# A change to a kernel

A Trainium2 kernel in Tile. Each change is traced through the code before it is run; then its result is given, and at the end why.

## The inputs

From the reference program:

~~~python
D_MODEL = 2048
BATCH = 1
SEQ = 256
DEPTH = 1
HEAD_DIM = 128
MIXER_HEADS = D_MODEL // 256
BRANCH_WIDTH = MIXER_HEADS * HEAD_DIM
N_BRANCHES = 3
FOX_HEADS = MIXER_HEADS
FOX_HEAD_DIM = HEAD_DIM
FOX_W = FOX_HEADS * FOX_HEAD_DIM
Q_BLOCK = 128
MLA_HEADS = MIXER_HEADS
MLA_Q_RANK = D_MODEL // 4
MLA_KV_RANK = D_MODEL // 4
MLA_NOPE_DIM = 128
MLA_ROPE_DIM = 64
MLA_V_DIM = 128
ROPE_THETA = 10000.0
GDN_HEADS = MIXER_HEADS
GDN_HEAD_DIM = HEAD_DIM
GDN_W = GDN_HEADS * GDN_HEAD_DIM
GDN_CONV = 4
GDN_CHUNK = 64
D_FF = 4 * D_MODEL
EPS = 1e-6
IN_SPLIT_SIZES = (FOX_W, FOX_W, FOX_W, FOX_HEADS,
                  MLA_Q_RANK, MLA_KV_RANK, MLA_ROPE_DIM,
                  3 * GDN_W, GDN_W, GDN_HEADS, GDN_HEADS,
                  N_BRANCHES * D_MODEL)
D_IN = sum(IN_SPLIT_SIZES)
kernel_name = 'hybrid_fox_mla_gdn_gated_parallel_block'
_drawn_inputs = setup_inputs
def setup_inputs(seed: int = 0) -> dict:
    key = jax.random.key(seed)
    ks = jax.random.split(key, 20)
    nrm = lambda k, shape, fan_in: jax.random.normal(k, shape, jnp.float32) * (fan_in ** -0.5)
    gain = lambda k, shape: 1.0 + 0.02 * jax.random.normal(k, shape, jnp.float32)
    dt = jnp.exp(jax.random.uniform(ks[10], (DEPTH, GDN_HEADS), jnp.float32,
                                    minval=math.log(1e-3), maxval=math.log(1e-1)))
    return {
        'x': jax.random.normal(ks[0], (BATCH, SEQ, D_MODEL), jnp.float32),
        'attn_norm': gain(ks[1], (DEPTH, D_MODEL)),
        'w_in': nrm(ks[2], (DEPTH, D_MODEL, D_IN), D_MODEL),
        'fox_fgate_bias': 2.0 + 0.5 * jax.random.normal(ks[3], (DEPTH, FOX_HEADS), jnp.float32),
        'mla_q_norm': gain(ks[4], (DEPTH, MLA_Q_RANK)),
        'mla_kv_norm': gain(ks[5], (DEPTH, MLA_KV_RANK)),
        'w_mla_uq': nrm(ks[6], (DEPTH, MLA_Q_RANK, MLA_HEADS, MLA_NOPE_DIM + MLA_ROPE_DIM), MLA_Q_RANK),
        'w_mla_ukv': nrm(ks[7], (DEPTH, MLA_KV_RANK, MLA_HEADS, MLA_NOPE_DIM + MLA_V_DIM), MLA_KV_RANK),
        'gdn_conv': nrm(ks[8], (DEPTH, GDN_CONV, 3 * GDN_W), GDN_CONV),
        'gdn_a_log': jnp.log(jax.random.uniform(ks[9], (DEPTH, GDN_HEADS), jnp.float32, minval=1.0, maxval=16.0)),
        'gdn_dt_bias': dt + jnp.log(-jnp.expm1(-dt)),
        'gdn_out_norm': gain(ks[11], (DEPTH, GDN_HEAD_DIM)),
        'w_branch': nrm(ks[12], (DEPTH, N_BRANCHES, BRANCH_WIDTH, D_MODEL), BRANCH_WIDTH),
        'w_out': nrm(ks[13], (DEPTH, D_MODEL, D_MODEL), D_MODEL),
        'mlp_norm': gain(ks[14], (DEPTH, D_MODEL)),
        'w_up': nrm(ks[15], (DEPTH, D_MODEL, D_FF), D_MODEL),
        'w_down': nrm(ks[16], (DEPTH, D_FF, D_MODEL), D_FF),
        'final_norm': gain(ks[17], (D_MODEL,)),
    }
def setup_inputs(seed=0):
    import zlib
    import numpy as np
    out = dict(_drawn_inputs(seed))
    spreads = {}
    factors = {'attn_norm': 4.028,
     'mla_q_norm': 24.116,
     'mla_kv_norm': 25.509,
     'gdn_out_norm': 21.669,
     'mlp_norm': 12.03,
     'final_norm': 22.374,
     'fox_fgate_bias': 2.991}
    for name, (base, spread) in spreads.items():
        noise = np.random.default_rng([zlib.crc32(name.encode()), seed]).standard_normal(out[name].shape)
        drawn = base * np.exp(spread * noise) if base else spread * noise
        out[name] = __import__('jax').numpy.asarray(drawn.astype(out[name].dtype))
    for name, factor in factors.items():
        out[name] = (out[name] * factor).astype(out[name].dtype)
    return out
~~~

## The kernel

This version passes the check below.

~~~python
import math
from contextlib import ExitStack
import numpy as np
import concourse.bass as bass
import concourse.tile as tile
from concourse import mybir
from concourse._compat import with_exitstack
F32 = mybir.dt.float32
F32R = mybir.dt.float32r
I32 = mybir.dt.int32
AF = mybir.ActivationFunctionType
ALU = mybir.AluOpType
AX = mybir.AxisListType
P = 128
DM = 2048
S = 256
NH = 8
HD = 128
DFF = 8192
EPS = 1e-6
NEG = -1.0e30
C_FQ, C_FK, C_FV, C_FF = 0, 1024, 2048, 3072
C_CQ, C_CKV, C_KPE = 3080, 3592, 4104
C_GQKV, C_GZ, C_GB, C_GA, C_GATE = 4168, 7240, 8264, 8272, 8280
K_ID, K_U, K_MASK, K_M1, K_M2, K_COS, K_SIN, K_TI = 0, 128, 256, 512, 640, 768, 832, 896
K_W = K_TI + 512
def shape_constants():
    c = np.zeros((P, K_W), np.float32)
    j = np.arange(P)
    c[:, K_ID:K_ID + P] = np.eye(P, dtype=np.float32)
    c[:, K_U:K_U + P] = (j[:, None] <= j[None, :])
    c[:, K_MASK + P:K_MASK + 2 * P] = np.where(j[None, :] > j[:, None], np.float32(-NEG), np.float32(0))
    b = j // 32
    c[:, K_M1:K_M1 + P] = (b[None, :] == b[:, None] + 1) & (b[:, None] % 2 == 0)
    c[:, K_M2:K_M2 + P] = (j[:, None] < 64) & (j[None, :] >= 64)
    inv = np.float32(10000.0) ** (-np.arange(0, 64, 2, dtype=np.float32) / np.float32(64))
    ang = np.arange(S, dtype=np.float32)[:, None] * inv[None, :].astype(np.float32)
    c[:, K_COS:K_COS + 64] = np.cos(ang).astype(np.float32).reshape(2, P, 32).transpose(1, 0, 2).reshape(P, 64)
    c[:, K_SIN:K_SIN + 64] = np.sin(ang).astype(np.float32).reshape(2, P, 32).transpose(1, 0, 2).reshape(P, 64)
    ti = np.zeros((2, 64, 16, 32), np.float32)
    for h in range(2):
        for k in range(16):
            ti[h, :, k, h * 16 + k] = 1.0
    c[:, K_TI:] = ti.reshape(P, 512)
    return c
@with_exitstack
def decoder_kernel(ctx: ExitStack, tc: tile.TileContext, x, attn_norm, w_in, fox_fgate_bias, mla_q_norm,
                   mla_kv_norm, w_mla_uq, w_mla_ukv, gdn_conv, gdn_a_log, gdn_dt_bias, gdn_out_norm,
                   w_branch, w_out, mlp_norm, w_up, w_down, final_norm, consts, out, dbg=None):
    nc = tc.nc
    V, A, PE, G = nc.vector, nc.scalar, nc.tensor, nc.gpsimd
    x, out = x[0], out[0]
    w_in, w_uq, w_ukv = w_in[0], w_mla_uq[0], w_mla_ukv[0]
    def pool(name, bufs, space=None):
        if space is None:
            return ctx.enter_context(tc.tile_pool(name=name, bufs=bufs))
        return ctx.enter_context(tc.tile_pool(name=name, bufs=bufs, space=space))
    cp = pool("cp", 1)
    wp = pool("wp", 4)
    mp = pool("mp", 14)
    tp = pool("tp", 3)
    sp = pool("sp", 1)
    pm = pool("pm", 4, bass.MemoryType.PSUM)
    px = pool("px", 4, bass.MemoryType.PSUM)
    dp = pool("dp", 1, bass.MemoryType.DRAM)
    cnt = [0]
    def nm(s):
        cnt[0] += 1
        return f"{s}_{cnt[0]}"
    def big(s, dt=F32, w=2048):
        return mp.tile([P, 2048], dt, tag="m8", name=nm(s))
    def t2(s="t2", dt=F32):
        return tp.tile([P, 512], dt, tag="t2", name=nm(s), bufs=8)
    def me(s):
        return tp.tile([P, 512], F32, tag="me", name=nm(s), bufs=3)
    def psx(s="px"):
        return px.tile([P, 512], F32, tag="px", name=nm(s))
    def small(shape, s="sm"):
        return sp.tile(shape, F32, tag=nm(s), name=nm(s))
    cst = cp.tile([P, K_W], F32, tag="cst", name="cst")
    nc.sync.dma_start(out=cst[:, 0:P], in_=consts[:, 0:P])
    ident = cst[:, K_ID:K_ID + P]
    U = cst[:, K_U:K_U + P]
    gv = cp.tile([40, P], F32, tag="gv", name="gv")
    for src, r, n in ((attn_norm, 0, 16), (mlp_norm, 16, 16), (mla_q_norm, 32, 4), (mla_kv_norm, 36, 4)):
        nc.gpsimd.dma_start(out=gv[r:r + n, :], in_=src[0].rearrange("(a p) -> a p", p=P))
    xs = [big(f"x{t}") for t in range(2)]
    for q in range(4):
        for t in range(2):
            nc.sync.dma_start(out=xs[t][:, q * 512:(q + 1) * 512], in_=x[t * P:(t + 1) * P, q * 512:(q + 1) * 512])
    nc.gpsimd.dma_start(out=cst[:, P:], in_=consts[:, P:])
    pst = psx()
    PE.transpose(pst[:, 0:40], gv, ident[0:40, 0:40])
    gcol = cp.tile([P, 40], F32, tag="gcol", name="gcol")
    V.tensor_copy(out=gcol, in_=pst[:, 0:40])
    def transpose_pair(src, ct0, kt0, g0, H, L):
        pv = psx("tr").rearrange("p (a b) -> p a b", a=2)
        for a in range(2):
            for t in range(2):
                PE.transpose(pv[:, a, t * P:(t + 1) * P], src(t, ct0 + a), ident)
        for a in range(2):
            g = gcol[:, g0 + a:g0 + a + 1]
            hh = H(kt0 + a)
            A.activation(out=hh, in_=pv[:, a, :], func=AF.Copy, scale=g)
            V.scalar_tensor_tensor(out=L(kt0 + a), in0=pv[:, a, :], scalar=g, in1=hh.bitcast(F32),
                                   op0=ALU.mult, op1=ALU.subtract)
    def hl_pair(s):
        h = [big(s + "H", F32R).rearrange("p (k t) -> p k t", t=S) for _ in range(2)]
        l = [big(s + "L", F32R).rearrange("p (k t) -> p k t", t=S) for _ in range(2)]
        return (lambda k: h[k // 8][:, k % 8, :]), (lambda k: l[k // 8][:, k % 8, :]), h, l
    uH, uL, _, _ = hl_pair("u")
    def rsqrt_(dst, src, n, s):
        yi = small([P, n], s + "i")
        y = small([P, n], s + "y")
        t = small([P, n], s + "t")
        V.tensor_scalar(out=yi.bitcast(I32), in0=src.bitcast(I32), scalar1=1, scalar2=None, op0=ALU.logical_shift_right)
        V.tensor_scalar(out=y.bitcast(I32), in0=yi.bitcast(I32), scalar1=-1, scalar2=0x5F3759DF, op0=ALU.mult, op1=ALU.add)
        for it in range(4):
            V.tensor_tensor(out=t, in0=y, in1=y, op=ALU.mult)
            V.tensor_tensor(out=t, in0=t, in1=src, op=ALU.mult)
            V.tensor_scalar(out=t, in0=t, scalar1=-0.5, scalar2=1.5, op0=ALU.mult, op1=ALU.add)
            V.tensor_tensor(out=dst if it == 3 else y, in0=y, in1=t, op=ALU.mult)
    for c in range(0, 16, 2):
        transpose_pair(lambda t, k: xs[t][:, k * P:(k + 1) * P], c, c, c, uH, uL)
    ssx = small([P, 2, 4], "ssx")
    for t in range(2):
        for q in range(4):
            j = t2("junk")
            A.activation(out=j, in_=xs[t][:, q * 512:(q + 1) * 512], func=AF.Square, accum_out=ssx[:, t, q:q + 1])
    def rstd_of(ss, parts, n, s):
        m = small([P, 2], s + "m")
        V.tensor_reduce(out=m, in_=ss, axis=AX.X, op=ALU.add)
        V.tensor_scalar(out=m, in0=m, scalar1=1.0 / n, scalar2=EPS, op0=ALU.mult, op1=ALU.add)
        r = small([P, 2], s + "r")
        rsqrt_(r, m, 2, s)
        return r
    rstd = rstd_of(ssx, 4, DM, "rx")
    CK = 2
    def gemm(lhsH, lhsL, W, row0, KT, blocks, evac):
        for bi, (c0, n) in enumerate(blocks):
            ps = [pm.tile([P, 512], F32, tag="mm", name=nm("mm")) for _ in range(2)]
            for kc in range(0, KT, CK):
                raw = wp.tile([P, CK, 512], F32, tag="raw", name=nm("raw"), bufs=4)
                r0 = row0 + kc * P
                nc.sync.dma_start(out=raw[:, :, :n], in_=W[r0:r0 + CK * P, c0:c0 + n].rearrange("(k p) n -> p k n", p=P))
                wh = wp.tile([P, CK, 512], F32R, tag="wh", name=nm("wh"), bufs=3)
                wl = wp.tile([P, CK, 512], F32R, tag="wl", name=nm("wl"), bufs=3)
                A.copy(out=wh[:, :, :n], in_=raw[:, :, :n])
                V.tensor_tensor(out=wl[:, :, :n], in0=raw[:, :, :n], in1=wh[:, :, :n].bitcast(F32), op=ALU.subtract)
                for kk in range(CK):
                    k = kc + kk
                    for t in range(2):
                        sl = slice(t * P, (t + 1) * P)
                        last = k == KT - 1
                        PE.matmul(ps[t][:, :n], lhsT=lhsH(k)[:, sl], rhs=wh[:, kk, :n], start=(k == 0), stop=False)
                        PE.matmul(ps[t][:, :n], lhsT=lhsH(k)[:, sl], rhs=wl[:, kk, :n], start=False, stop=False)
                        PE.matmul(ps[t][:, :n], lhsT=lhsL(k)[:, sl], rhs=wh[:, kk, :n], start=False, stop=last)
            for t in range(2):
                evac(bi, t, ps[t][:, :n])
    def split_blocks(c0, c1):
        k = -(-(c1 - c0) // 512)
        w = -(-(c1 - c0) // (4 * k)) * 4
        r = []
        while c0 < c1:
            r.append((c0, min(w, c1 - c0)))
            c0 += w
        return r
    evc = [0]
    def scaled_evac(o, i, t):
        evc[0] += 1
        if evc[0] % 2:
            A.activation(out=o, in_=i, func=AF.Copy, scale=rstd[:, t:t + 1])
        else:
            V.tensor_scalar(out=o, in0=i, scalar1=rstd[:, t:t + 1], scalar2=None, op0=ALU.mult)
    def ev_copy(o, i):
        evc[0] += 1
        if evc[0] % 2:
            A.copy(out=o, in_=i)
        else:
            V.tensor_copy(out=o, in_=i)
    cw_r = cp.tile([96, P], F32, tag="cw_r", name="cw_r")
    nc.gpsimd.dma_start(out=cw_r, in_=gdn_conv[0].rearrange("j (c p) -> (j c) p", p=P))
    pst = psx()
    PE.transpose(pst[:, 0:96], cw_r, ident[0:96, 0:96])
    cw = cp.tile([P, 96], F32, tag="cw", name="cw")
    V.tensor_copy(out=cw, in_=pst[:, 0:96])
    vec = cp.tile([P, 24 + HD], F32, tag="vec", name="vec")
    for src, o, n in ((gdn_dt_bias, 0, 8), (gdn_a_log, 8, 8), (fox_fgate_bias, 16, 8), (gdn_out_norm, 24, HD)):
        nc.gpsimd.dma_start(out=vec[:, o:o + n], in_=src.broadcast_to([P, n]))
    dtb, alog, fbias, onorm = vec[:, 0:8], vec[:, 8:16], vec[:, 16:24], vec[:, 24:24 + HD]
    def softplus_parts(z, n, s):
        ab = small([P, n], s + "a")
        V.scalar_tensor_tensor(out=ab, in0=z, scalar=-1.0, in1=z, op0=ALU.mult, op1=ALU.max)
        e = small([P, n], s + "e")
        A.activation(out=e, in_=ab, func=AF.Exp, scale=-1.0)
        d = small([P, n], s + "d")
        V.tensor_scalar(out=d, in0=e, scalar1=2.0, scalar2=None, op0=ALU.add)
        V.reciprocal(out=d, in_=d)
        r = small([P, n], s + "r")
        V.tensor_tensor(out=r, in0=e, in1=d, op=ALU.mult)
        r2 = small([P, n], s + "q")
        V.tensor_tensor(out=r2, in0=r, in1=r, op=ALU.mult)
        p = small([P, n], s + "p")
        V.tensor_scalar(out=p, in0=r2, scalar1=2.0 / 17, scalar2=2.0 / 15, op0=ALU.mult, op1=ALU.add)
        for k in (13, 11, 9, 7, 5, 3, 1):
            V.tensor_tensor(out=p, in0=p, in1=r2, op=ALU.mult)
            V.tensor_scalar(out=p, in0=p, scalar1=2.0 / k, scalar2=None, op0=ALU.add)
        V.tensor_tensor(out=p, in0=p, in1=r, op=ALU.mult)
        return p, e
    ones = cp.tile([P, P], F32, tag="ones", name="ones")
    V.memset(ones, 1.0)
    def bc(ap, n):
        return ap.unsqueeze(2).broadcast_to(list(ap.shape) + [n])
    def attend(h, logits, bias, vtile, o):
        ps = psx("lg")
        logits(ps)
        sl = t2("sl")[:, 0:384]
        pp = t2("pp")[:, 0:384]
        st = tp.tile([P, 6], F32, tag="st", name=nm("st"), bufs=6)
        for t in range(2):
            r = slice(0, P) if t == 0 else slice(P, 384)
            V.tensor_tensor_reduce(out=sl[:, r], in0=ps[:, r], in1=bias(t), scale=1.0, scalar=3.0e38,
                                   op0=ALU.add, op1=ALU.min, accum_out=st[:, t:t + 1])
            A.activation(out=pp[:, r], in_=sl[:, r], func=AF.Exp, scale=-1.0, bias=st[:, t:t + 1], accum_out=st[:, 2 + t:3 + t])
        V.reciprocal(out=st[:, 4:6], in_=st[:, 2:4])
        for t in range(2):
            r = slice(0, P) if t == 0 else slice(P, 384)
            V.tensor_scalar(out=pp[:, r], in0=pp[:, r], scalar1=st[:, 4 + t:5 + t], scalar2=None, op0=ALU.mult)
        pt = psx("pT")
        for b in range(3):
            PE.transpose(pt[:, b * P:(b + 1) * P], pp[:, b * P:(b + 1) * P], ident)
        pT = t2("pT")[:, 0:384]
        ev_copy(pT, pt[:, 0:384])
        po = psx("po")
        hs = slice(h * P, (h + 1) * P)
        PE.matmul(po[:, 0:S], lhsT=vtile[:, 0, hs], rhs=pT[:, 0:S], start=True, stop=False)
        PE.matmul(po[:, P:S], lhsT=vtile[:, 1, hs], rhs=pT[:, S:384], start=False, stop=True)
        ev_copy(o[:, h, :], po[:, 0:S])
    lat = mp.tile([P, 2048], F32, tag="lat", name="lat", bufs=1).rearrange("p (t c) -> p t c", t=2)
    latk = sp.tile([P, 2, 72], F32, tag="latk", name="latk")
    blocks = split_blocks(C_FF, C_GQKV)
    def lat_evac(bi, t, ps):
        c0, n = blocks[bi]
        for a, b, d in ((C_FF, C_CQ, latk[:, t, 0:8]), (C_CQ, C_KPE, lat[:, t, :]), (C_KPE, C_GQKV, latk[:, t, 8:72])):
            lo, hi = max(a, c0), min(b, c0 + n)
            if lo < hi:
                scaled_evac(d[:, lo - a:hi - a], ps[:, lo - c0:hi - c0], t)
    gemm(uH, uL, w_in, 0, 16, blocks, lat_evac)
    def latent(off, gain0, s):
        ss = small([P, 2, 1], s + "ss")
        for t in range(2):
            j = t2("junk")
            A.activation(out=j, in_=lat[:, t, off:off + 512], func=AF.Square, accum_out=ss[:, t, :])
        r = rstd_of(ss, 1, 512, s)
        cn = [t2(s + "n") for _ in range(2)]
        for t in range(2):
            V.tensor_scalar(out=cn[t], in0=lat[:, t, off:off + 512], scalar1=r[:, t:t + 1], scalar2=None, op0=ALU.mult)
        HL = big("cHL", F32R).rearrange("p (a k t) -> p a k t", a=2, k=4)
        H, L = HL[:, 0], HL[:, 1]
        for c in range(0, 4, 2):
            transpose_pair(lambda t, k: cn[t][:, k * P:(k + 1) * P], c, c, gain0 + c, lambda k: H[:, k, :], lambda k: L[:, k, :])
        return H, L
    cos = cst[:, K_COS:K_COS + 64].rearrange("p (t j) -> p t j", t=2)
    sin = cst[:, K_SIN:K_SIN + 64].rearrange("p (t j) -> p t j", t=2)
    def load_split(src, n):
        r = []
        for k in range(2):
            raw = wp.tile([P, CK, 512], F32, tag="raw", name=nm("raw"), bufs=4)
            src(raw, k)
            wh = wp.tile([P, CK, 512], F32R, tag="wh", name=nm("wh"), bufs=3)
            wl = wp.tile([P, CK, 512], F32R, tag="wl", name=nm("wl"), bufs=3)
            A.copy(out=wh, in_=raw)
            V.tensor_tensor(out=wl, in0=raw, in1=wh.bitcast(F32), op=ALU.subtract)
            r.append((wh, wl))
        return r
    def by_token(w, H, L, t):
        ps = psx("bt")
        for k in range(4):
            wh, wl = w[k // 2]
            sl = slice(t * P, (t + 1) * P)
            PE.matmul(ps, lhsT=H[:, k, sl], rhs=wh[:, k % 2, :], start=(k == 0), stop=False)
            PE.matmul(ps, lhsT=H[:, k, sl], rhs=wl[:, k % 2, :], start=False, stop=False)
            PE.matmul(ps, lhsT=L[:, k, sl], rhs=wh[:, k % 2, :], start=False, stop=(k == 3))
        return ps
    def by_feature(w, H, L, dst, scale):
        for a in range(2):
            ps = psx("bf").rearrange("p (a t) -> p a t", a=2)
            for b in range(2):
                cs = slice((2 * a + b) * P, (2 * a + b + 1) * P)
                for k in range(4):
                    wh, wl = w[k // 2]
                    PE.matmul(ps[:, b, :], lhsT=wh[:, k % 2, cs], rhs=H[:, k, :], start=(k == 0), stop=False)
                    PE.matmul(ps[:, b, :], lhsT=wh[:, k % 2, cs], rhs=L[:, k, :], start=False, stop=False)
                    PE.matmul(ps[:, b, :], lhsT=wl[:, k % 2, cs], rhs=H[:, k, :], start=False, stop=(k == 3))
            evc[0] += 1
            if scale == 1.0:
                ev_copy(dst[:, 2 * a:2 * a + 2, :], ps)
            else:
                A.activation(out=dst[:, 2 * a:2 * a + 2, :], in_=ps, func=AF.Copy, scale=scale)
    def w_rows(w, k, h0, h1, d0, d1):
        return w[k * S:(k + 1) * S, h0:h1, d0:d1].rearrange("(k p) h d -> p k h d", p=P)
    def load_heads(w, h0, h1, d0, d1):
        def f(raw, k):
            d = raw.rearrange("p k (h d) -> p k h d", h=h1 - h0)
            for kk in range(2):
                r0 = k * S + kk * P
                nc.sync.dma_start(out=d[:, kk], in_=w[r0:r0 + P, h0:h1, d0:d1])
        return load_split(f, 512)
    def rope(dst, src, t, nh):
        c = cos[:, t, :].unsqueeze(1).broadcast_to([P, nh, 32])
        s = sin[:, t, :].unsqueeze(1).broadcast_to([P, nh, 32])
        a, b = (z.rearrange("p (h j) -> p h j", j=32)[:, 0:nh, :] for z in (lambda q: (q[:, 0:256], q[:, 256:512]))(t2("ro")))
        x1, x2 = src[:, :, 0:32], src[:, :, 32:64]
        V.tensor_tensor(out=a, in0=x1, in1=c, op=ALU.mult)
        V.tensor_tensor(out=b, in0=x2, in1=s, op=ALU.mult)
        V.tensor_tensor(out=dst[:, :, 0:32], in0=a, in1=b, op=ALU.subtract)
        a, b = (z.rearrange("p (h j) -> p h j", j=32)[:, 0:nh, :] for z in (lambda q: (q[:, 0:256], q[:, 256:512]))(t2("ro")))
        V.tensor_tensor(out=a, in0=x2, in1=c, op=ALU.mult)
        V.tensor_tensor(out=b, in0=x1, in1=s, op=ALU.mult)
        V.tensor_tensor(out=dst[:, :, 32:64], in0=a, in1=b, op=ALU.add)
    pe = big("pe")
    kpT = pe[:, 0:S]
    qpT = pe[:, 1024:].rearrange("p (a t) -> p a t", a=4)
    def mla_prep():
        pk = psx("pk")
        for t in range(2):
            kr = tp.tile([P, 2, 64], F32, tag="kr", name=nm("kr"), bufs=2)
            rope(kr[:, 0:1, :], latk[:, t, 8:72].unsqueeze(1), t, 1)
            V.tensor_copy(out=kr[:, 1, :], in_=kr[:, 0, :])
            PE.transpose(pk[:, t * P:(t + 1) * P], kr.rearrange("p a b -> p (a b)"), ident)
        V.tensor_copy(out=kpT, in_=pk[:, 0:S])
        return latent(512, 36, "kv"), latent(0, 32, "cq")
    def mla(kv, cq):
        sc = -(192 ** -0.5)
        cH, cL = kv
        knT = big("knT").rearrange("p (h t) -> p h t", t=S)
        for g in range(2):
            by_feature(load_heads(w_ukv, 4 * g, 4 * g + 4, 0, 128), cH, cL, knT[:, 4 * g:4 * g + 4, :], 1.0)
        vt = big("mv").rearrange("p (t c) -> p t c", t=2)
        for g in range(2):
            w = load_heads(w_ukv, 4 * g, 4 * g + 4, 128, 256)
            for t in range(2):
                ev_copy(vt[:, t, g * 512:(g + 1) * 512], by_token(w, cH, cL, t))
        cH, cL = cq
        qnT = big("qnT").rearrange("p (h t) -> p h t", t=S)
        for g in range(2):
            by_feature(load_heads(w_uq, 4 * g, 4 * g + 4, 0, 128), cH, cL, qnT[:, 4 * g:4 * g + 4, :], sc)
        w = load_heads(w_uq, 0, 8, 128, 192)
        for t in range(2):
            ps = by_token(w, cH, cL, t)
            qr = t2("qr")
            rope(qr.rearrange("p (h d) -> p h d", d=64), ps.rearrange("p (h d) -> p h d", d=64), t, 8)
            pq = psx("pq").rearrange("p (a t) -> p a t", a=4)
            for a in range(4):
                PE.transpose(pq[:, a, :], qr[:, a * P:(a + 1) * P], ident)
            A.activation(out=qpT[:, :, t * P:(t + 1) * P], in_=pq, func=AF.Copy, scale=sc)
        o = big("om").rearrange("p (h t) -> p h t", t=S)
        for h in range(NH):
            def logits(ps):
                r = slice(64 * (h % 2), 64 * (h % 2) + 64)
                PE.matmul(ps[:, 0:P], lhsT=qnT[:, h, 0:P], rhs=knT[:, h, 0:P], start=True, stop=False)
                PE.matmul(ps[:, 0:P], lhsT=qpT[r, h // 2, 0:P], rhs=kpT[r, 0:P], start=False, stop=True)
                PE.matmul(ps[:, P:384], lhsT=qnT[:, h, P:], rhs=knT[:, h, :], start=True, stop=False)
                PE.matmul(ps[:, P:384], lhsT=qpT[r, h // 2, P:], rhs=kpT[r, :], start=False, stop=True)
            attend(h, logits, lambda t: cst[:, K_MASK + P:K_MASK + S] if t == 0 else cst[:, K_MASK:K_MASK + S], vt, o)
        return o
    fqT = big("fqT").rearrange("p (h t) -> p h t", t=S)
    fkT = big("fkT").rearrange("p (h t) -> p h t", t=S)
    fv = big("fv").rearrange("p (t c) -> p t c", t=2)
    def fox_evac_at(b0):
        return lambda bi, t, ps: fox_evac(bi + b0, t, ps)
    def fox_evac(bi, t, ps):
        if bi >= 4:
            scaled_evac(fv[:, t, (bi - 4) * 512:(bi - 3) * 512], ps, t)
            return
        e = me("fe")
        scaled_evac(e, ps, t)
        pt = psx("ft").rearrange("p (a t) -> p a t", a=4)
        for a in range(4):
            PE.transpose(pt[:, a, :], e[:, a * P:(a + 1) * P], ident)
        h0 = (bi % 2) * 4
        if bi < 2:
            A.activation(out=fqT[:, h0:h0 + 4, t * P:(t + 1) * P], in_=pt, func=AF.Copy, scale=-(HD ** -0.5))
        else:
            ev_copy(fkT[:, h0:h0 + 4, t * P:(t + 1) * P], pt)
    def fox_decay():
        z = small([P, 2, 8], "fz")
        for t in range(2):
            V.scalar_tensor_tensor(out=z[:, t, :], in0=latk[:, t, 0:8], scalar=-1.0, in1=fbias, op0=ALU.mult, op1=ALU.subtract)
        zf = z.rearrange("p t h -> p (t h)")
        lp, _ = softplus_parts(zf, 16, "sf")
        nl = small([P, 16], "nl")
        V.scalar_tensor_tensor(out=nl, in0=zf, scalar=0.0, in1=lp, op0=ALU.max, op1=ALU.add)
        pc = psx("fc")
        PE.matmul(pc[:, 0:16], lhsT=U, rhs=nl, start=True, stop=False)
        PE.matmul(pc[:, 8:16], lhsT=ones, rhs=nl[:, 0:8], start=False, stop=True)
        ncum = small([P, 16], "ncum")
        V.tensor_copy(out=ncum, in_=pc[:, 0:16])
        pr = psx("fr")
        PE.transpose(pr[0:16, 0:P], ncum, ident)
        rT = sp.tile([16, P], F32, tag="frT", name="frT")
        V.tensor_scalar(out=rT, in0=pr[0:16, 0:P], scalar1=-1.0, scalar2=None, op0=ALU.mult)
        fd = dp.tile([8, 2, P], F32, tag="fd", name="fd")
        for t in range(2):
            nc.gpsimd.dma_start(out=fd[:, t, :], in_=rT[8 * t:8 * t + 8, :])
        rows = big("frow")
        nc.gpsimd.dma_start(out=rows, in_=fd.rearrange("h t p -> (h t p)").unsqueeze(0).broadcast_to([P, 2048]))
        return ncum, rows.rearrange("p (h s) -> p h s", s=S)
    def fox():
        ncum, rows = fox_decay()
        o = big("of").rearrange("p (h t) -> p h t", t=S)
        for h in range(NH):
            def logits(ps):
                PE.matmul(ps[:, 0:P], lhsT=fqT[:, h, 0:P], rhs=fkT[:, h, 0:P], start=True, stop=True)
                PE.matmul(ps[:, P:384], lhsT=fqT[:, h, P:], rhs=fkT[:, h, :], start=True, stop=True)
            def bias(t):
                n = P if t == 0 else S
                b = t2("fb")[:, 0:n]
                V.scalar_tensor_tensor(out=b, in0=rows[:, h, 0:n], scalar=ncum[:, t * 8 + h:t * 8 + h + 1],
                                       in1=(cst[:, K_MASK + P:K_MASK + S] if t == 0 else cst[:, K_MASK:K_MASK + S]),
                                       op0=ALU.add, op1=ALU.add)
                return b
            attend(h, logits, bias, fv, o)
        return o
    kq = [big("kq").rearrange("p (h w t) -> p h w t", h=4, w=2) for _ in range(2)]
    vtok = big("vtok").rearrange("p (t c) -> p t c", t=2)
    gx = {}
    def gqkv_evac(bi, t, ps):
        e = me("gq")
        scaled_evac(e, ps, t)
        gx[t] = e
        if t == 0:
            return
        for a in range(2):
            pt = psx("cv").rearrange("p (a b) -> p a b", a=2)
            y = t2("y").rearrange("p (a b) -> p a b", a=2)
            for b in range(2):
                c = 2 * a + b
                for tt in range(2):
                    PE.transpose(pt[:, b, tt * P:(tt + 1) * P], gx[tt][:, c * P:(c + 1) * P], ident)
                ct = bi * 4 + c
                A.activation(out=y[:, b, :], in_=pt[:, b, :], func=AF.Copy, scale=cw[:, 72 + ct:73 + ct])
                for d in range(1, 4):
                    V.scalar_tensor_tensor(out=y[:, b, d:], in0=pt[:, b, 0:S - d],
                                           scalar=cw[:, (3 - d) * 24 + ct:(3 - d) * 24 + ct + 1],
                                           in1=y[:, b, d:], op0=ALU.mult, op1=ALU.add)
            ct = bi * 4 + 2 * a
            if ct < 16:
                h = ct % 8
                A.activation(out=kq[h // 4][:, h % 4:h % 4 + 2, 1 - ct // 8, :], in_=y, func=AF.Silu)
            else:
                h = ct - 16
                A.activation(out=y, in_=y, func=AF.Silu)
                pb = psx("vb").rearrange("p (t b d) -> p t b d", t=2, b=2)
                for tt in range(2):
                    for b in range(2):
                        PE.transpose(pb[:, tt, b, :], y[:, b, tt * P:(tt + 1) * P], ident)
                ev_copy(vtok[:, :, h * P:(h + 2) * P], pb.rearrange("p t b d -> p t (b d)"))
    zg = big("zg").rearrange("p (t c) -> p t c", t=2)
    gba = small([P, 2, 16], "gba")
    def gz_evac_at(blocks):
        def f(bi, t, ps):
            c0, n = blocks[bi]
            z0, z1 = c0 - C_GZ, min(c0 + n, C_GB) - C_GZ
            A.activation(out=zg[:, t, z0:z1], in_=ps[:, 0:z1 - z0], func=AF.Silu, scale=rstd[:, t:t + 1])
            if c0 + n > C_GB:
                V.tensor_scalar(out=gba[:, t, :], in0=ps[:, z1 - z0:n], scalar1=rstd[:, t:t + 1], scalar2=None, op0=ALU.mult)
        return f
    zblocks = split_blocks(C_GZ, C_GATE)
    def gdn():
        V.tensor_tensor(out=zg.rearrange("p t (h d) -> p (t h) d", d=HD), in0=zg.rearrange("p t (h d) -> p (t h) d", d=HD),
                        in1=onorm.unsqueeze(1).broadcast_to([P, 16, HD]), op=ALU.mult)
        z = small([P, 2, 2, 8], "gz")
        V.tensor_tensor(out=z[:, 0], in0=gba[:, :, 8:16], in1=dtb.unsqueeze(1).broadcast_to([P, 2, 8]), op=ALU.add)
        V.tensor_copy(out=z[:, 1], in_=gba[:, :, 0:8])
        zf = z.rearrange("p a t h -> p (a t h)")
        lp, e = softplus_parts(zf, 32, "sg")
        ng = small([P, 16], "ng")
        V.scalar_tensor_tensor(out=ng, in0=zf[:, 0:16], scalar=0.0, in1=lp[:, 0:16], op0=ALU.max, op1=ALU.add)
        ea = small([P, 8], "ea")
        A.activation(out=ea, in_=alog, func=AF.Exp)
        gl = small([P, 2, 8], "gl")
        V.scalar_tensor_tensor(out=gl, in0=ng.rearrange("p (t h) -> p t h", t=2), scalar=-1.0,
                               in1=ea.unsqueeze(1).broadcast_to([P, 2, 8]), op0=ALU.mult, op1=ALU.mult)
        beta = small([P, 16], "beta")
        V.tensor_scalar(out=beta, in0=zf[:, 16:32], scalar1=0.0, scalar2=None, op0=ALU.min)
        A.activation(out=beta, in_=beta, func=AF.Exp)
        b1 = small([P, 16], "b1")
        V.tensor_scalar(out=b1, in0=e[:, 16:32], scalar1=1.0, scalar2=None, op0=ALU.add)
        V.reciprocal(out=b1, in_=b1)
        V.tensor_tensor(out=beta, in0=beta, in1=b1, op=ALU.mult)
        glf = gl.rearrange("p t h -> p (t h)")
        pc = psx("pc")
        PE.matmul(pc[:, 0:16], lhsT=U, rhs=glf, start=True, stop=True)
        PE.matmul(pc[:, 16:24], lhsT=ones, rhs=glf[:, 0:8], start=True, stop=True)
        gc = small([P, 24], "gc")
        V.tensor_copy(out=gc, in_=pc[:, 0:24])
        pr = psx("pr")
        PE.transpose(pr[0:16, 0:P], gc[:, 0:16], ident)
        gcT = sp.tile([16, P], F32, tag="gcT", name="gcT")
        V.tensor_copy(out=gcT, in_=pr[0:16, 0:P])
        gcd = dp.tile([16 * P], F32, tag="gcd", name="gcd")
        nc.gpsimd.dma_start(out=gcd.rearrange("(a b) -> a b", a=16), in_=gcT)
        E = big("E")
        nc.gpsimd.dma_start(out=E, in_=gcd.unsqueeze(0).broadcast_to([P, 16 * P]))
        Ev = E.rearrange("p (u i) -> p u i", u=16)
        for u in range(16):
            V.tensor_scalar(out=Ev[:, u, :], in0=Ev[:, u, :], scalar1=gc[:, u:u + 1], scalar2=0.0, op0=ALU.subtract, op1=ALU.min)
        A.activation(out=E, in_=E, func=AF.Exp)
        V.tensor_tensor(out=Ev, in0=Ev, in1=U.unsqueeze(1).broadcast_to([P, 16, P]), op=ALU.mult)
        ex = small([P, 16], "ex")
        V.tensor_tensor(out=ex[:, 0:8], in0=gc[:, 16:24], in1=gc[:, 0:8], op=ALU.subtract)
        V.tensor_copy(out=ex[:, 8:16], in_=gc[:, 8:16])
        A.activation(out=ex, in_=ex, func=AF.Exp)
        yield
        pn = psx("pn")
        for g in range(2):
            sq = big("sq").rearrange("p (h w t) -> p h w t", h=4, w=2)
            A.activation(out=sq, in_=kq[g], func=AF.Square)
            for h in range(4):
                for w in range(2):
                    for t in range(2):
                        c = w * 16 + t * 8 + g * 4 + h
                        PE.matmul(pn[:, c:c + 1], lhsT=sq[:, h, w, t * P:(t + 1) * P], rhs=ones[:, 0:1], start=True, stop=True)
        nrm = small([P, 32], "nrm")
        V.tensor_scalar(out=nrm, in0=pn[:, 0:32], scalar1=EPS, scalar2=None, op0=ALU.add)
        rn = small([P, 32], "rn")
        rsqrt_(rn, nrm, 32, "rn")
        nk = small([P, 16], "nk")
        V.tensor_tensor(out=nk, in0=nrm[:, 0:16], in1=rn[:, 0:16], op=ALU.mult)
        s = small([P, 16], "s")
        V.tensor_tensor(out=s, in0=rn[:, 0:16], in1=rn[:, 0:16], op=ALU.mult)
        V.tensor_tensor(out=s, in0=s, in1=beta, op=ALU.mult)
        ns = small([P, 16], "ns")
        V.tensor_scalar(out=ns, in0=s, scalar1=-1.0, scalar2=None, op0=ALU.mult)
        kS_ = big("kS").rearrange("p (a h d) -> p a h d", a=2, h=8)
        kt0, S1 = kS_[:, 0], kS_[:, 1]
        for g in range(2):
            pt = psx("k0").rearrange("p (h d) -> p h d", h=4)
            for h in range(4):
                PE.transpose(pt[:, h, :], kq[g][:, h, 0, 0:P], ident)
            ev_copy(kt0[:, 4 * g:4 * g + 4, :], pt)
        XT = Ev
        AT = big("AT").rearrange("p (u i) -> p u i", u=16)
        for t in range(2):
            for g in range(4):
                pg = psx("pg").rearrange("p (h w i) -> p h w i", h=2, w=2)
                for hh in range(2):
                    h = 2 * g + hh
                    kk = kq[h // 4]
                    PE.matmul(pg[:, hh], lhsT=kk[:, h % 4, 0, t * P:(t + 1) * P], rhs=kk[:, h % 4, :, t * P:(t + 1) * P], start=True, stop=True)
                u0 = t * 8 + 2 * g
                V.tensor_tensor(out=AT[:, u0:u0 + 2, :], in0=pg[:, :, 1, :], in1=Ev[:, u0:u0 + 2, :], op=ALU.mult)
                for hh in range(2):
                    V.scalar_tensor_tensor(out=XT[:, u0 + hh, :], in0=pg[:, hh, 0, :], scalar=ns[:, u0 + hh:u0 + hh + 1],
                                           in1=Ev[:, u0 + hh, :], op0=ALU.mult, op1=ALU.mult)
        nd = dp.tile([4, 16, 32, 32], F32, tag="nd", name="nd")
        for b in range(4):
            nc.gpsimd.dma_start(out=nd[b].rearrange("u j i -> j u i"), in_=XT[32 * b:32 * b + 32, :, 32 * b:32 * b + 32])
        NT = big("NT")
        Nb = NT[:, 0:1024].rearrange("p (j i) -> p j i", j=32)
        T = NT[:, 1024:1536].rearrange("p (c i) -> p c i", c=16)
        for hf in range(2):
            nc.gpsimd.dma_start(out=Nb[64 * hf:64 * hf + 64], in_=nd.rearrange("b u j i -> (b u) j i"))
        G.affine_select(out=Nb, in_=Nb, pattern=[[1, 32], [-1, 32]], compare_op=ALU.not_equal, fill=1.0, base=0, channel_multiplier=0)
        G.tensor_copy(out=T, in_=cst[:, K_TI:].rearrange("p (c i) -> p c i", c=16))
        tmp = t2("fs").rearrange("p (c j) -> p c j", c=16)
        for i in range(1, 32):
            V.tensor_tensor(out=tmp[:, :, 0:i + 1], in0=T[:, :, 0:i + 1],
                            in1=Nb[:, 0:i + 1, i].unsqueeze(1).broadcast_to([P, 16, i + 1]), op=ALU.mult)
            V.tensor_reduce(out=T[:, :, i], in_=tmp[:, :, 0:i + 1], axis=AX.X, op=ALU.add)
        td = dp.tile([P, 16, 32], F32, tag="td", name="td")
        nc.gpsimd.dma_start(out=td, in_=T)
        DT = big("DT")
        G.memset(DT, 0.0)
        DT = DT.rearrange("p (u i) -> p u i", u=16)
        tdv = td.rearrange("(f b u) c i -> f b c u i", f=2, b=4)
        for b in range(4):
            for f in range(2):
                r0 = 32 * b + 16 * f
                nc.gpsimd.dma_start(out=DT[r0:r0 + 16, :, 32 * b:32 * b + 32], in_=tdv[f, b])
        def quads(f, s):
            r = []
            for g in range(4):
                p = psx(s).rearrange("p (u i) -> p u i", u=4)
                for k in range(4):
                    f(p[:, k, :], 4 * g + k)
                r.append(p)
            return r
        def b16(s):
            return big(s).rearrange("p (u i) -> p u i", u=16)
        def us(g):
            return slice(4 * g, 4 * g + 4)
        D, OD = b16("D"), b16("OD")
        O = mp.tile([P, 2048], F32, tag="lat", name="O", bufs=1).rearrange("p (u i) -> p u i", u=16)
        for g, p in enumerate(quads(lambda o, u: PE.transpose(o, DT[:, u, :], ident), "pD")):
            ev_copy(D[:, us(g), :], p)
        for off in (K_M1, K_M2):
            for g in range(4):
                V.tensor_tensor(out=O[:, us(g), :], in0=XT[:, us(g), :], in1=cst[:, off:off + P].unsqueeze(1).broadcast_to([P, 4, P]), op=ALU.mult)
            for g, p in enumerate(quads(lambda o, u: PE.matmul(o, lhsT=O[:, u, :], rhs=D[:, u, :], start=True, stop=True), "pO")):
                ev_copy(OD[:, us(g), :], p)
            if off == K_M1:
                for g, p in enumerate(quads(lambda o, u: PE.matmul(o, lhsT=DT[:, u, :], rhs=OD[:, u, :], start=True, stop=True), "pD1")):
                    V.tensor_tensor(out=D[:, us(g), :], in0=D[:, us(g), :], in1=p, op=ALU.add)
            for g, p in enumerate(quads(lambda o, u: PE.matmul(o, lhsT=OD[:, u, :], rhs=DT[:, u, :], start=True, stop=True), "pD2")):
                V.tensor_tensor(out=DT[:, us(g), :], in0=DT[:, us(g), :], in1=p, op=ALU.add)
        yield
        R = vtok.rearrange("p t (h d) -> p (t h) d", d=HD)
        V.tensor_tensor(out=R, in0=R, in1=bc(nk, HD), op=ALU.mult)
        og = R
        def quad(f, s):
            p = psx(s).rearrange("p (u i) -> p u i", u=4)
            for k in range(4):
                f(p[:, k, :], k)
            return p
        def q4(s):
            return t2(s).rearrange("p (u d) -> p u d", u=4)
        for t in range(2):
            qs, vv = {}, {}
            gu = [(g, t * 8 + 4 * g, slice(t * 8 + 4 * g, t * 8 + 4 * g + 4)) for g in range(2)]
            if t == 1:
                for g, u0, u in gu:
                    p = quad(lambda o, k: PE.matmul(o, lhsT=kq[g][:, k, 0, P:], rhs=S1[:, 4 * g + k, :], start=True, stop=True), "kS")
                    ks = q4("ks")
                    V.tensor_tensor(out=ks, in0=p, in1=bc(ex[:, u], P), op=ALU.mult)
                    V.tensor_tensor(out=R[:, u, :], in0=R[:, u, :], in1=ks, op=ALU.subtract)
            for g, u0, u in gu:
                p = quad(lambda o, k: PE.matmul(o, lhsT=DT[:, u0 + k, :], rhs=R[:, u0 + k, :], start=True, stop=True), "Y")
                vv[g] = q4("vv")
                V.tensor_tensor(out=vv[g], in0=p, in1=bc(s[:, u], P), op=ALU.mult)
            if t == 0:
                for g, u0, u in gu:
                    ve = q4("ve")
                    V.tensor_tensor(out=ve, in0=vv[g], in1=bc(ex[:, u], P), op=ALU.mult)
                    p = quad(lambda o, k: PE.matmul(o, lhsT=kt0[:, 4 * g + k, :], rhs=ve[:, k, :], start=True, stop=True), "S1")
                    ev_copy(S1[:, 4 * g:4 * g + 4, :], p)
            for g, u0, u in gu:
                if t == 1:
                    p = quad(lambda o, k: PE.matmul(o, lhsT=kq[g][:, k, 1, P:], rhs=S1[:, 4 * g + k, :], start=True, stop=True), "qS")
                    qs = q4("qs")
                    V.tensor_tensor(out=qs, in0=p, in1=bc(ex[:, u], P), op=ALU.mult)
                p = quad(lambda o, k: PE.matmul(o, lhsT=AT[:, u0 + k, :], rhs=vv[g][:, k, :], start=True, stop=True), "oo")
                if t == 0:
                    ev_copy(og[:, u, :], p)
                else:
                    V.tensor_tensor(out=og[:, u, :], in0=qs, in1=p, op=ALU.add)
        sq = AT
        ms = small([P, 16], "ms")
        A.activation(out=sq, in_=og, func=AF.Square)
        V.tensor_reduce(out=ms, in_=sq, axis=AX.X, op=ALU.add)
        c = small([P, 16], "c")
        V.tensor_scalar(out=c, in0=rn[:, 16:32], scalar1=HD ** -0.5, scalar2=None, op0=ALU.mult)
        V.tensor_tensor(out=ms, in0=ms, in1=c, op=ALU.mult)
        V.tensor_tensor(out=ms, in0=ms, in1=c, op=ALU.mult)
        V.tensor_scalar(out=ms, in0=ms, scalar1=1.0 / HD, scalar2=EPS, op0=ALU.mult, op1=ALU.add)
        f = small([P, 16], "f")
        rsqrt_(f, ms, 16, "f")
        V.tensor_tensor(out=f, in0=f, in1=c, op=ALU.mult)
        V.tensor_tensor(out=og, in0=og, in1=bc(f, HD), op=ALU.mult)
        V.tensor_tensor(out=og, in0=og, in1=zg.rearrange("p t (h d) -> p (t h) d", d=HD), op=ALU.mult)
        H = big("ogH", F32R).rearrange("p (h t) -> p h t", t=S)
        L = big("ogL", F32R).rearrange("p (h t) -> p h t", t=S)
        for t in range(2):
            for g in range(2):
                p = quad(lambda o, k: PE.transpose(o, og[:, t * 8 + 4 * g + k, :], ident), "oT")
                hh = H[:, 4 * g:4 * g + 4, t * P:(t + 1) * P]
                A.copy(out=hh, in_=p)
                V.tensor_tensor(out=L[:, 4 * g:4 * g + 4, t * P:(t + 1) * P], in0=p, in1=hh.bitcast(F32), op=ALU.subtract)
        o_gdn.extend((H, L))
        yield
    gd = dp.tile([S, 3 * DM], F32, tag="gd", name="gd")
    def gates(b0, b1):
        def gate_evac(bi, t, ps):
            e = me("ge")
            scaled_evac(e, ps, t)
            nc.gpsimd.dma_start(out=gd[t * P:(t + 1) * P, (b0 + bi) * 512:(b0 + bi + 1) * 512], in_=e)
        gemm(uH, uL, w_in, 0, 16, [(C_GATE + i * 512, 512) for i in range(b0, b1)], gate_evac)
    g_cols = [(C_GQKV + i * 512, 512) for i in range(6)]
    fox_cols = [(i * 512, 512) for i in range(6)]
    prep = mla_prep()
    gemm(uH, uL, w_in, 0, 16, fox_cols[0:1], fox_evac_at(0))
    o_mla = mla(*prep)
    gemm(uH, uL, w_in, 0, 16, fox_cols[1:], fox_evac_at(1))
    o_fox = fox()
    gemm(uH, uL, w_in, 0, 16, zblocks, gz_evac_at(zblocks))
    o_gdn = []
    delta = gdn()
    next(delta)
    gemm(uH, uL, w_in, 0, 16, g_cols[0:4], lambda bi, t, ps: gqkv_evac(bi, t, ps))
    next(delta)
    gemm(uH, uL, w_in, 0, 16, g_cols[4:6], lambda bi, t, ps: gqkv_evac(bi + 4, t, ps))
    next(delta)
    gates(0, 12)
    def split_o(o, s):
        H = big(s + "H", F32R).rearrange("p (h t) -> p h t", t=S)
        L = big(s + "L", F32R).rearrange("p (h t) -> p h t", t=S)
        A.copy(out=H, in_=o)
        V.tensor_tensor(out=L, in0=o, in1=H.bitcast(F32), op=ALU.subtract)
        return H, L
    oH, oL = zip(split_o(o_fox, "of"), split_o(o_mla, "om"), o_gdn)
    def to_hl(src, H, L, n, t):
        pt = psx("hl").rearrange("p (a t) -> p a t", a=4)
        for a in range(4):
            PE.transpose(pt[:, a, :], src[:, a * P:(a + 1) * P], ident)
        r = slice((n % 2) * 4, (n % 2) * 4 + 4)
        c = slice(t * P, (t + 1) * P)
        h = H[n // 2][:, r, c]
        A.copy(out=h, in_=pt)
        V.tensor_tensor(out=L[n // 2][:, r, c], in0=pt, in1=h.bitcast(F32), op=ALU.subtract)
    mH, mL, mHt, mLt = hl_pair("m")
    for n in range(4):
        acc = [t2("acc") for _ in range(2)]
        for b in range(3):
            def evac(bi, t, ps, b=b, n=n, acc=acc):
                g = t2("gate")
                nc.gpsimd.dma_start(out=g, in_=gd[t * P:(t + 1) * P, b * DM + n * 512:b * DM + (n + 1) * 512])
                A.activation(out=g, in_=g, func=AF.Sigmoid)
                if b == 0:
                    V.tensor_tensor(out=acc[t], in0=ps, in1=g, op=ALU.mult)
                else:
                    V.tensor_tensor(out=g, in0=ps, in1=g, op=ALU.mult)
                    V.tensor_tensor(out=acc[t], in0=acc[t], in1=g, op=ALU.add)
                if b == 2:
                    to_hl(acc[t], mHt, mLt, n, t)
            gemm(lambda k, b=b: oH[b][:, k, :], lambda k, b=b: oL[b][:, k, :], w_branch[0, b], 0, 8, [(n * 512, 512)], evac)
    x2 = [big(f"xx{t}") for t in range(2)]
    for t in range(2):
        nc.gpsimd.dma_start(out=x2[t], in_=x[t * P:(t + 1) * P, :])
    hH, hL, hHt, hLt = hl_pair("h")
    ss2 = small([P, 2, 4], "ss2")
    def out_evac(n, t, ps):
        xb = x2[t][:, n * 512:(n + 1) * 512]
        V.tensor_tensor(out=xb, in0=ps, in1=xb, op=ALU.add)
        j = t2("junk")
        A.activation(out=j, in_=xb, func=AF.Square, accum_out=ss2[:, t, n:n + 1])
        if t == 1:
            for a in range(0, 4, 2):
                transpose_pair(lambda tt, k: x2[tt][:, k * P:(k + 1) * P], n * 4 + a, n * 4 + a, 16 + n * 4 + a, hH, hL)
    gemm(mH, mL, w_out[0], 0, 16, [(n * 512, 512) for n in range(4)], out_evac)
    r2 = rstd_of(ss2, 4, DM, "r2")
    r2s = small([P, 2], "r2s")
    V.tensor_tensor(out=r2s, in0=r2, in1=r2, op=ALU.mult)
    fg = big("fg")
    nc.gpsimd.dma_start(out=fg, in_=final_norm.unsqueeze(0).broadcast_to([P, DM]))
    ss3 = small([P, 2, 4], "ss3")
    for c in range(4):
        dH, dL, dHt, dLt = hl_pair("d")
        def up_evac(n, t, ps):
            r = t2("r")
            A.activation(out=r, in_=ps, func=AF.Relu)
            V.tensor_tensor(out=r, in0=r, in1=r, op=ALU.mult)
            to_hl(r, dHt, dLt, n, t)
        gemm(hH, hL, w_up[0], 0, 16, [(c * 2048 + n * 512, 512) for n in range(4)], up_evac)
        def down_evac(n, t, ps):
            xb = x2[t][:, n * 512:(n + 1) * 512]
            V.scalar_tensor_tensor(out=xb, in0=ps, scalar=r2s[:, t:t + 1], in1=xb, op0=ALU.mult, op1=ALU.add)
            if c == 3:
                j = t2("junk")
                A.activation(out=j, in_=xb, func=AF.Square, accum_out=ss3[:, t, n:n + 1])
        gemm(dH, dL, w_down[0], c * 2048, 16, [(n * 512, 512) for n in range(4)], down_evac)
    r3 = rstd_of(ss3, 4, DM, "r3")
    for n in range(4):
        for t in range(2):
            xb = x2[t][:, n * 512:(n + 1) * 512]
            V.scalar_tensor_tensor(out=xb, in0=xb, scalar=r3[:, t:t + 1], in1=fg[:, n * 512:(n + 1) * 512], op0=ALU.mult, op1=ALU.mult)
            nc.sync.dma_start(out=out[t * P:(t + 1) * P, n * 512:(n + 1) * 512], in_=xb)
_INS = ['x', 'attn_norm', 'w_in', 'fox_fgate_bias', 'mla_q_norm', 'mla_kv_norm', 'w_mla_uq', 'w_mla_ukv',
        'gdn_conv', 'gdn_a_log', 'gdn_dt_bias', 'gdn_out_norm', 'w_branch', 'w_out', 'mlp_norm', 'w_up',
        'w_down', 'final_norm']
def kernel(**inputs):
    import concourse.bacc as _bacc
    from concourse.bass_utils import run_bass_kernel_spmd as _run
    nc = _bacc.Bacc("TRN2", target_bir_lowering=False, num_devices=1)
    arrays, args = {}, []
    given = [(n, inputs[n]) for n in _INS] + [("consts", shape_constants())]
    for name, a in given:
        a = np.ascontiguousarray(a)
        arrays[f"in_{name}_dram"] = a
        args.append(nc.dram_tensor(f"in_{name}_dram", a.shape, mybir.dt.from_np(a.dtype), kind="ExternalInput").ap())
    args.append(nc.dram_tensor("out_0_dram", (1, S, DM), F32, kind="ExternalOutput").ap())
    with tile.TileContext(nc, schedule_with_timeline_sim=True) as tc:
        decoder_kernel(tc, *args)
    r = _run(nc, [arrays], core_ids=[0])
    return r.results[0]["out_0_dram"]
~~~

## The check

Each version is built for the chip and then run in the instruction-level simulator with its race detector on. The run must end, and the outputs must be finite and agree with the reference within bounds. A version can fail by a data race, a semaphore race, a deadlock, NaN or inf, wrong values, a read of memory that it has not written, or a refusal by the build. The simulator fills memory that was never written with NaN and refuses most reads of bytes that still belong to an earlier tile. Tile gives a tile its slot at its first write; tiles of one tag take their slots in the order in which the code first writes them, while other ready work may be reordered; a deadlock over slots is found when the kernel is built.

## Change 1, to the kernel above

~~~diff
--- before.py
+++ after.py
@@ -57,7 +57,7 @@
         return ctx.enter_context(tc.tile_pool(name=name, bufs=bufs, space=space))
     cp = pool("cp", 1)
     wp = pool("wp", 4)
-    mp = pool("mp", 14)
+    mp = pool("mp", 1)
     tp = pool("tp", 3)
     sp = pool("sp", 1)
     pm = pool("pm", 4, bass.MemoryType.PSUM)
@@ -67,8 +67,8 @@
     def nm(s):
         cnt[0] += 1
         return f"{s}_{cnt[0]}"
-    def big(s, dt=F32, w=2048):
-        return mp.tile([P, 2048], dt, tag="m8", name=nm(s))
+    def big(s, dt=F32, tag="m8"):
+        return mp.tile([P, 2048], dt, tag=tag, name=nm(s), bufs=13 if tag == "m8" else 1)
     def t2(s="t2", dt=F32):
         return tp.tile([P, 512], dt, tag="t2", name=nm(s), bufs=8)
     def me(s):
@@ -236,7 +236,7 @@
         PE.matmul(po[:, 0:S], lhsT=vtile[:, 0, hs], rhs=pT[:, 0:S], start=True, stop=False)
         PE.matmul(po[:, P:S], lhsT=vtile[:, 1, hs], rhs=pT[:, S:384], start=False, stop=True)
         ev_copy(o[:, h, :], po[:, 0:S])
-    lat = mp.tile([P, 2048], F32, tag="lat", name="lat", bufs=1).rearrange("p (t c) -> p t c", t=2)
+    lat = big("lat", tag="m8a").rearrange("p (t c) -> p t c", t=2)
     latk = sp.tile([P, 2, 72], F32, tag="latk", name="latk")
     blocks = split_blocks(C_FF, C_GQKV)
     def lat_evac(bi, t, ps):
@@ -333,7 +333,7 @@
     def mla(kv, cq):
         sc = -(192 ** -0.5)
         cH, cL = kv
-        knT = big("knT").rearrange("p (h t) -> p h t", t=S)
+        knT = big("knT", tag="m8b").rearrange("p (h t) -> p h t", t=S)
         for g in range(2):
             by_feature(load_heads(w_ukv, 4 * g, 4 * g + 4, 0, 128), cH, cL, knT[:, 4 * g:4 * g + 4, :], 1.0)
         vt = big("mv").rearrange("p (t c) -> p t c", t=2)
@@ -342,7 +342,7 @@
             for t in range(2):
                 ev_copy(vt[:, t, g * 512:(g + 1) * 512], by_token(w, cH, cL, t))
         cH, cL = cq
-        qnT = big("qnT").rearrange("p (h t) -> p h t", t=S)
+        qnT = big("qnT", tag="m8a").rearrange("p (h t) -> p h t", t=S)
         for g in range(2):
             by_feature(load_heads(w_uq, 4 * g, 4 * g + 4, 0, 128), cH, cL, qnT[:, 4 * g:4 * g + 4, :], sc)
         w = load_heads(w_uq, 0, 8, 128, 192)
@@ -423,7 +423,7 @@
             attend(h, logits, bias, fv, o)
         return o
     kq = [big("kq").rearrange("p (h w t) -> p h w t", h=4, w=2) for _ in range(2)]
-    vtok = big("vtok").rearrange("p (t c) -> p t c", t=2)
+    vtok = big("vtok", tag="m8b").rearrange("p (t c) -> p t c", t=2)
     gx = {}
     def gqkv_evac(bi, t, ps):
         e = me("gq")
@@ -557,7 +557,7 @@
         nd = dp.tile([4, 16, 32, 32], F32, tag="nd", name="nd")
         for b in range(4):
             nc.gpsimd.dma_start(out=nd[b].rearrange("u j i -> j u i"), in_=XT[32 * b:32 * b + 32, :, 32 * b:32 * b + 32])
-        NT = big("NT")
+        NT = big("NT", tag="m8a")
         Nb = NT[:, 0:1024].rearrange("p (j i) -> p j i", j=32)
         T = NT[:, 1024:1536].rearrange("p (c i) -> p c i", c=16)
         for hf in range(2):
@@ -592,7 +592,7 @@
         def us(g):
             return slice(4 * g, 4 * g + 4)
         D, OD = b16("D"), b16("OD")
-        O = mp.tile([P, 2048], F32, tag="lat", name="O", bufs=1).rearrange("p (u i) -> p u i", u=16)
+        O = big("O", tag="m8a").rearrange("p (u i) -> p u i", u=16)
         for g, p in enumerate(quads(lambda o, u: PE.transpose(o, DT[:, u, :], ident), "pD")):
             ev_copy(D[:, us(g), :], p)
         for off in (K_M1, K_M2):
~~~

### Trace

1. Hunks in order.
 - `mp = pool("mp", 1)`: the pool default drops from 14 to 1.
 - `big(s, dt, tag)`: tag "m8" gets `bufs=13`, any other tag gets 1.
 - `lat` goes from tag "lat" to "m8a".
 - `knT` goes from m8 to "m8b".
 - `qnT` goes from m8 to "m8a".
 - `vtok` goes from m8 to "m8b".
 - `NT` goes from m8 to "m8a".
 - `O` goes from "lat" to "m8a".
 - No shapes, operands or engine instructions change.

2. Space. The old layout was 14 m8 slots plus 1 lat slot, so 15 tiles of 2048 x 4 = 8192 bytes per partition. The new one is 13 + 1 + 1 = 15. The total is unchanged. Every `mp.tile` call now goes through `big`, so the pool default of 1 reaches no tile. The removed parameter `w` was never passed by a caller, and `big(s + "H", F32R)` still passes dt second. This closes.

3. Tag m8a, one slot, first-write order `lat`, `qnT`, `NT`, `O`.
 - `lat` is last read in `latent(0, 32, "cq")` inside `mla_prep`, by Square and by the `cn[t]` scaling. `qnT` is written later in `mla`, by `by_feature`, and needs only the cq tile. The slot frees.
 - `qnT` is last read by the MLA logits. `NT` is written much later by `nc.gpsimd.dma_start(out=Nb[...])`.
 - `NT` ends with `nc.gpsimd.dma_start(out=td, in_=T)`. `O` is written after D, which depends on `DT`, which is loaded from `td`. NT is finished before O needs the slot.
 No cycle arises in m8a.

4. Tag m8b, order `knT`, `vtok`. `knT` is last read by the MLA logits. `vtok` is written in `gqkv_evac` when `ct >= 16`, in `g_cols[4:6]`. This tag is sound.

5. Tag m8, 13 slots, early trips.
 - `x0, x1, uH0, uL0, uH1, uL1`: 6 live. After `ssx` and the transposes the x tiles leave, so 4 remain.
 - `pe`, kv `cHL`, cq `cHL`: 7. `fqT`: 8. `mv`: 9. The two cHL tiles leave; with `om` the live set is u x4, pe, fqT, mv, om = 8.
 - After `mla`: u x4, fqT, om = 6. Then `fkT`, `fv`, `frow`, `of`: 10.
 - After `fox`: u x4, om, of = 6.
 All of these fit in 13.

6. The m8 tag inside `gdn()`.
 - `zg`: 7. `E`: 8. `kq` x2 during `g_cols[0:4]` (bi 0 writes kq[0], bi 1 writes kq[1]): 10.
 - Second part: `sq` x2 reach 12, and both are released after the `pn` matmuls.
 - `kS`: 11. `AT`: 12. `DT` (memset): 13, all slots used.
 - `D`, first written by `ev_copy(D[:, us(g), :], p)`: 14. `OD` comes later still.
 Is D really the fourteenth, or is one of the thirteen already releasable?

7. Each of the thirteen when D is to be written.
 - `uH0, uH1, uL0, uL1`: read by the later `gemm(... g_cols[4:6] ...)` and by `gates(0, 12)`.
 - `om`, `of`: read by `split_o`, whose H and L tiles are m8 tiles first written after D.
 - `zg`: read by the last multiply of the third part.
 - `kq` x2: read by the third part's `kq[g][:, k, 0, P:]` and `kq[g][:, k, 1, P:]`.
 - `kS`: its `S1` half is written and read in the third part, and `kt0` is read there.
 - `AT`: read by the "oo" matmuls, then reused as `sq`.
 - `DT`: transposed into D and used by "pD1", "pD2" and "Y".
 - `E`: `XT = Ev`, read by `V.tensor_tensor(out=O[:, us(g), :], in0=XT[:, us(g), :], ...)` for both K_M1 and K_M2.
 Nothing leaves by itself.

8. Can E be released before D? The K_M2 write of `O` overwrites the K_M1 data, so it waits for `PE.matmul(o, lhsT=O[:, u, :], rhs=D[:, u, :], ...)`. That matmul reads D. So E's last read depends on D having been written, and D has no slot while E is live. That is a cycle.

9. Can reordering release the u tiles first, now that `vtok` no longer queues in m8? The gemms of `g_cols[4:6]` could start into pm. Each of the four `gqkv_evac` calls takes a "me" tile, and that tag has 3 slots. Such a tile is released only after its transposes into `psx("cv")`. The px tag has 4 slots, and its tiles are first written in code order. The four "pD" tiles precede "cv", and they wait for the `ev_copy` into D. The "pO", "pD1" and "pD2" tiles also come first. So no "cv" tile is written, no "me" tile returns, and the fourth `me` is stuck. `gates` needs further `me` tiles behind it. The u tiles cannot leave.

10. The count against the passing constant of 14. There `NT` was in m8: 12 tiles up to AT, then NT makes 13 and DT makes 14. NT leaves after the `td` DMA, and D takes that slot, giving exactly 14. At `OD`, the four "pO" quads fit in the 4 px slots without evacuation. The K_M2 writes of O can therefore finish with E, and OD takes E's slot, again 14. The old constant was tight and agrees with this count. Moving NT out lowers only the NT/DT peak. The peak at D (u 4, om, of, zg, kq 2, E, kS, AT, DT, D = 14) contains none of the moved tiles `knT`, `qnT`, `vtok`, `NT`, so removing one slot hits it directly.

11. Remaining places, briefly. In the third part D and OD are gone and vtok is in m8b, so `ogH` and `ogL` would fit. The later hl_pair sets peak below 13 as well: m x4, xx x2, h x4, then h x4, xx x2, fg, d x4 = 11 with one chunk's d tiles. These are reached only past D.

12. Forecast: the sums, the single-slot tags and the operand rules are sound. The tile `D` needs a fourteenth m8 slot while thirteen live tiles each wait on D or on work ordered behind it. This holds on every schedule, because px and m8 both keep code order. It should be found as a deadlock over slots when the kernel is built.

Verdict before the run: it deadlocks (chance of passing: 4 in 100).

### Result

The version deadlocked.

~~~text
DeadlockException: Deadlock detected!
Tile gq_920_4609 (needed by I-4610, InstTensorScalarPtr from kernel.py::174) is waiting for a slot of tag 'me' of pool 'tp' (bufs=3); all of that tag's slots are held by gq_885_4415, gq_886_4417, gq_919_4607.
Tile mm_998_4968 (needed by I-4978, InstMatmult from kernel.py::155) is waiting for a slot of tag 'mm' of pool 'pm' (bufs=4); all of that tag's slots are held by mm_894_4462, mm_969_4815, mm_970_4816, mm_997_4967.
Tile wh_1009_5025 (needed by I-5027, InstTensorCopy from kernel.py::148) is waiting for a slot of tag 'wh' of pool 'wp' (bufs=3); all of that tag's slots are held by wh_1000_4971, wh_1003_4989, wh_1006_5007.
Tile raw_1020_5095 (needed by I-5096, InstDMACopy from kernel.py::145) is waiting for a slot of tag 'raw' of pool 'wp' (bufs=4); all of that tag's slots are held by raw_1008_5023, raw_1011_5041, raw_1014_5059, raw_1017_5077.
Tile D_832_4114 (needed by I-4137, InstTensorCopy from kernel.py::178) is waiting for a slot of tag 'm8' of pool 'mp' (bufs=13); all of that tag's slots are held by AT_820_3978, DT_831_4104, E_667_3153, kS_817_3965, kq_120_685, kq_121_686, of_488_2434, om_268_1404, uH_4_100, uH_5_101, uL_6_102, uL_7_103, zg_123_688.
If the tiles on a line above must be live at the same time, raise bufs= for their tag or give some of them another tag.
  line 782, in kernel: with tile.TileContext(nc, schedule_with_timeline_sim=True) as tc:
~~~

## Trying a fix

Steps 6 to 8 found it. Tile D_832_4114 is the fourteenth m8 tile; the message lists step 7's thirteen holders under bufs=13. D must leave m8. m8b is idle between knT's last read and vtok's first write, so it can hold D without another slot.

~~~diff
--- before.py
+++ after.py
@@ -592,5 +592,6 @@
         def us(g):
             return slice(4 * g, 4 * g + 4)
-        D, OD = b16("D"), b16("OD")
+        D = big("D", tag="m8b").rearrange("p (u i) -> p u i", u=16)
+        OD = b16("OD")
         O = big("O", tag="m8a").rearrange("p (u i) -> p u i", u=16)
         for g, p in enumerate(quads(lambda o, u: PE.transpose(o, DT[:, u, :], ident), "pD")):
~~~

The m8b order becomes knT, D, vtok: the MLA logits finish knT, and D's last reads need nothing from vtok. The space total is unchanged. The main risk is OD, which finds the thirteen m8 slots full and must take E's; the four pO tiles fit in px, so the K_M2 products can finish with E first, as in the passing kernel. Later peaks stay within 13. Chance of passing: 90 in 100.

The patched version passed the check.

The run confirms that `D` fits in "m8b" and that `OD` finds an m8 slot with `bufs=13`; the patched version was not run on a chip. The patch cures the fault and keeps the change. `vtok` now also waits for `D`'s last read through its slot, but the px tag already set that order: the "cv" tiles come after the "pD2" tiles, which read the `OD` made by the last matmuls that read `D`. "D must leave m8" is too strong: `kt0` and `S1` serve only the third part, so writing `kS` later is another place to mend.

## Why change 1 failed

The rule is from the setup: a tile gets its slot at its first write, in code order within a tag, and a slot returns only after the last use of its tile. A cycle arises when every holder waits on the tile without a slot. In the original kernel 14 slots protected these lines: `NT` was in m8, and `D` could take its slot.

On a chip. The build stops while the instructions are being ordered, so no program exists and nothing reaches a chip.

The trace in hindsight. The forecast was right. Step 8 decided it, on the inventory of step 7, and step 9 closed the escape by reordering.

Two side remarks in step 3 do not hold. It says that `qnT` "needs only the cq tile"; `by_feature` also reads `wh` and `wl` from `load_heads`. It also says that `O` "is written after D", as though that put `NT` first; the first write of `O` reads only `XT` and `cst`, so it does not depend on `D`. It waits for the slot of `NT` all the same, and `NT` does not wait on `O`. Neither remark touches the finding.

The patched version also ran past `D`. Its pass agrees with step 10, where `OD` takes the slot of `E`, and with step 11, which found no deadlock in the later parts with 13 slots.

To carry over. When a change lowers a tag's slot count and moves some tiles out of it, recount the live tiles at every first write in that tag, above all where none of the moved tiles is live. Then check whether the last read of each holder depends on the waiting tile, directly or through another tag's write order.
